# A change to a kernel

A Trainium2 kernel in raw Bass. Each change is traced through the code before it is run; then its result is given, and at the end why.

## The inputs

From the reference program:

~~~python
D_MODEL = 2048
BATCH = 1
SEQ = 512
DEPTH = 1
DEC_BATCH = 8
DEC_SEQ = 1
PAST_LEN = 2048
PAGE_SIZE = 128
N_HEADS = 16
N_KV_HEADS = 2
HEAD_DIM = 64
GROUP = N_HEADS // N_KV_HEADS
ATTN_WIDTH = N_HEADS * HEAD_DIM
KV_WIDTH = N_KV_HEADS * HEAD_DIM
WINDOW = 128
BLOCK = WINDOW
ROPE_THETA = 10000.0
CONV_WIDTH = D_MODEL // 2
CONV_K = 3
D_FF = 5632
PLE_DIM = 256
RMS_EPS = 1e-6
IN_COLS = ATTN_WIDTH + 2 * KV_WIDTH + 3 * CONV_WIDTH + 2 * D_MODEL
kernel_name = "hybrid_swa_sink_shortconv_convffn_step"
_drawn_inputs = setup_inputs
def setup_inputs(seed: int = 0) -> dict:
    key = jax.random.key(seed)
    ks = jax.random.split(key, 26)
    f32 = jnp.float32
    def nrm(k, shape, scale=1.0):
        return jax.random.normal(k, shape, f32) * scale
    def gain(k):
        return 1.0 + 0.05 * jax.random.normal(k, (DEPTH, D_MODEL), f32)
    return {
        "x_prompt": nrm(ks[0], (BATCH, SEQ, D_MODEL)),
        "x_sample": nrm(ks[1], (DEC_BATCH, DEC_SEQ, D_MODEL)),
        "state_attn_k": nrm(ks[2], (DEPTH, DEC_BATCH, WINDOW, N_KV_HEADS, HEAD_DIM)),
        "state_attn_v": nrm(ks[3], (DEPTH, DEC_BATCH, WINDOW, N_KV_HEADS, HEAD_DIM)),
        "state_conv": nrm(ks[4], (DEPTH, DEC_BATCH, CONV_K - 1, CONV_WIDTH)),
        "state_ffn_conv": nrm(ks[5], (DEPTH, DEC_BATCH, CONV_K - 1, D_FF)),
        "p_prompt": nrm(ks[6], (DEPTH, BATCH, SEQ, PLE_DIM)),
        "p_sample": nrm(ks[7], (DEPTH, DEC_BATCH, DEC_SEQ, PLE_DIM)),
        "norm_mix_pre": gain(ks[8]),
        "norm_mix_post": gain(ks[9]),
        "norm_ffn_pre": gain(ks[10]),
        "norm_ffn_post": gain(ks[11]),
        "w_in": nrm(ks[12], (DEPTH, D_MODEL, IN_COLS), D_MODEL ** -0.5),
        "attn_sinks": nrm(ks[13], (DEPTH, N_HEADS), 0.5),
        "conv_w": nrm(ks[14], (DEPTH, CONV_K, CONV_WIDTH), CONV_K ** -0.5),
        "w_attn_branch": nrm(ks[15], (DEPTH, ATTN_WIDTH, D_MODEL), ATTN_WIDTH ** -0.5),
        "w_conv_branch": nrm(ks[16], (DEPTH, CONV_WIDTH, D_MODEL), CONV_WIDTH ** -0.5),
        "b_gate": nrm(ks[17], (DEPTH, 2, D_MODEL), 0.02),
        "w_o": nrm(ks[18], (DEPTH, D_MODEL, D_MODEL), D_MODEL ** -0.5),
        "w_ffn_up": nrm(ks[19], (DEPTH, D_MODEL, 2 * D_FF), D_MODEL ** -0.5),
        "ffn_conv_w": nrm(ks[20], (DEPTH, CONV_K, D_FF), CONV_K ** -0.5),
        "ffn_conv_b": nrm(ks[21], (DEPTH, D_FF), 0.02),
        "w_ffn_down": nrm(ks[22], (DEPTH, D_FF, D_MODEL), D_FF ** -0.5),
        "w_ple": nrm(ks[23], (DEPTH, PLE_DIM, D_MODEL), PLE_DIM ** -0.5),
        "w_ple_gate": nrm(ks[24], (DEPTH, D_MODEL, D_MODEL), D_MODEL ** -0.5),
    }
def setup_inputs(seed=0):
    import zlib
    import numpy as np
    out = dict(_drawn_inputs(seed))
    spreads = {}
    factors = {'attn_sinks': 8.0, 'b_gate': 8.0, 'ffn_conv_b': 5.062}
    for name, (base, spread) in spreads.items():
        noise = np.random.default_rng([zlib.crc32(name.encode()), seed]).standard_normal(out[name].shape)
        drawn = base * np.exp(spread * noise) if base else spread * noise
        out[name] = __import__('jax').numpy.asarray(drawn.astype(out[name].dtype))
    for name, factor in factors.items():
        out[name] = (out[name] * factor).astype(out[name].dtype)
    return out
~~~

## The kernel

This version passes the check below. Parts that the changes do not touch are left out, as marked.

~~~python
from contextlib import ExitStack
import concourse.bass as bass
from concourse import mybir
import numpy as np
P = 128
D = 2048
KD = D // P
TP, TS = 512, 8
T = TP + TS
HALF = T // 2
HD, NH, NKV, GRP = 64, 16, 2, 8
KA = NH * HD // P
# ... lines 13 to 16 left out
BLK = 128
# ... lines 18 to 20 left out
KH = 8
U_Q, U_CONV, U_SIG = 2, 6, 18
U_O, N_O = 32, KD // 2
U_UP = U_O + KD // 2
U_DOWN = U_UP + KF
DOWN_NK = (8, 8, 6)
U_GATE = U_DOWN + 8 * 3
U_END = U_GATE + KD // 2
SETS = ((0, U_O, 8), (U_O, 8, 8), (U_UP, KF, 8),
        (U_DOWN, 8, 8), (U_DOWN + 8, 8, 8), (U_DOWN + 16, 8, 6), (U_GATE, 8, 8))
NBR = 2 * KD
PLAIN = (0, U_UP, U_GATE)
# ... lines 33 to 50 left out
def h_of(u, j, h=0):
    return 14 * u + 2 * j + h + (2 * NBR if u >= U_O else 0) + (NPH if u >= U_UP else 0)
# ... lines 53 to 62 left out
def build(nc, sstream, x_in, p_in, chan_in, sinkp_in, sinks_in, cstate_in, fstate_in,
# ... lines 64 to 67 left out
    with ExitStack() as ctx:
# ... lines 69 to 152 left out
        before = sub("before", [P, BLK])
# ... lines 154 to 174 left out
        pl_sb = [sub(f"pl_sb{i}", [P, 2, T]) for i in range(2)]
        xx_sb = [sub(f"xx_sb{i}", [P, 2, T]) for i in range(2)]
# ... lines 177 to 208 left out
        pair = [ctx.enter_context(nc.psum_tensor(f"pair{i}", [P, 2, 512], f32)) for i in range(4)]
# ... lines 210 to 236 left out
        S_GATE = len(SETS) - 1
# ... lines 238 to 289 left out
        def f_tile(t):
            c = min(t // 16, 2)
            upper, k = divmod(t - 16 * c, DOWN_NK[c])
# ... lines 293 to 309 left out
        def slot_free(eng, s, j):
            if s == 1 and j == 6:
                eng.wait_ge(v_used, BR_H + 2 * NBR)
            elif s:
                before = HOLDS[s - 1].index(HOLDS[s][j])
                eng.wait_ge(v_used, h_of(SETS[s][0] - 1, before, 1) + 1)
        def sem(name):
            return ctx.enter_context(nc.semaphore(name))
# ... lines 318 to 385 left out
        v_used = sem("v_used")
# ... lines 387 to 395 left out
        c11_out = sem("c11_out")
        c12_out = sem("c12_out")
        c21_out = sem("c21_out")
        c22_out = sem("c22_out")
# ... lines 400 to 404 left out
        h2_rdy = sem("h2_rdy")
# ... lines 406 to 421 left out
        pl_in = [sem(f"pl_in{i}") for i in range(2)]
        xx_in = [sem(f"xx_in{i}") for i in range(2)]
        sig_ready = sem("sig_ready")
        gated = sem("gated")
        x_out = sem("x_out")
# ... lines 427 to 431 left out
        def _(sp):
            def load(r, parts=(2, 0, 1, 3)):
                nk = DOWN_NK[2] if r_of(U_DOWN + 16) <= r < r_of(U_GATE) else KH
                for q in parts:
# ... lines 436 to 441 left out
                    elif r >= 2:
                        w, j = unit_of(r - 2), (5, 5, 4, 6)[q]
                        if w in PLAIN:
                            sp.wait_ge(v_used, h_of(w, 0) + (6, 14, 6, 14)[q])
                        elif in_fp32(w, j):
                            sp.wait_ge(v_used, h_of(w, j, 1) + 1)
# ... lines 448 to 451 left out
            def kv_piece(q, a, b, done):
                c = slice(a % KH * P, (a % KH + b - a) * P)
                sp.dma_start(s_raw[0][q][:, c], sstream[0, q, :, c]).then_inc(done, 16)
# ... lines 455 to 462 left out
            for dst, src in ((ident[:, :], ident_in),
# ... lines 464 to 466 left out
                sp.dma_start(dst, src).then_inc(tab_ready, 16)
            load(2)
            for dst, src in ((kold_out, kstate_in), (vold_out, vstate_in),
                             (cold_out, cst1_in), (fold_out, fst1_in)):
                sp.dma_start(dst, src).then_inc(copy_done, 16)
# ... lines 472 to 500 left out
            sp.wait_ge(v_used, h_of(u, 1, 1) + 1)
# ... lines 502 to 507 left out
            sp.wait_ge(v_used, h_of(u, 6, 1) + 1)
# ... lines 509 to 519 left out
            def product_done(u, j):
                sp.wait_ge(v_used, h_of(u, j, 1) + 1)
            PIECES = (("11", 0, 0), ("12", 0, 1), ("21", 1, 0), ("22", 1, 1))
            def x_piece(u, dram, n, slot):
                name, upper, half = PIECES[n]
# ... lines 525 to 533 left out
            def f_store(t):
                def forms(a):
                    return f_scr[a:a + 2, :, row, :].rearrange("n p t -> p n t")
                upper, k, row = f_tile(t)
# ... lines 538 to 610 left out
            def gate_in(i):
                if i == 0:
                    sp.wait_ge(v_used, h_of(U_GATE - 1, 6, 1) + 1)
                if i == 1:
                    sp.wait_ge(v_used, h_of(U_GATE + 1, 5, 1) + 1)
                    sp.wait_ge(o_rdy, 14 * S_GATE + 2 * low_order(S_GATE).index(5) + 2)
                    sp.wait_ge(t4_done, 2 * of_form(S_GATE) + 2)
# ... lines 618 to 621 left out
                sp.dma_start((pl_sb[i % 2] if i else pl_first)[:, :, :], ple_scr[:, 2 * i:2 * i + 2, :])\
                  .then_inc(pl_in[i % 2], 16)
                if i >= 3:
                    sp.wait_ge(x_out, 2 * i - 2)
                if i:
                    sp.dma_start(xx_sb[i % 2][:, :, :], x2_scr[:, 2 * i:2 * i + 2, :])\
                      .then_inc(xx_in[i % 2], 16)
            def gate_store(i):
                for n in range(2):
                    sp.wait_ge(x_out, 2 * i + n + 1)
# ... lines 632 to 656 left out
        def _(pe):
# ... lines 658 to 765 left out
            def bank_of(j, parity):
                a, b = banks[(parity, 3, parity, 2, parity, 3, parity)[j]]
                return pair[a][:, b, 0:HALF]
            def banks_free(s, u, j, parity):
                copies = 1 - earlier(u, s)
                if j == 0 and not (isinstance(u, int) and u < 2):
                    pe.wait_ge(c21_out, u - 1)
                if j == 1 and not (isinstance(u, int) and u == 0):
                    pe.wait_ge(c12_out, u)
                if j == 2:
                    pe.wait_ge(r1_out, u + copies)
                if j == 3 and not (isinstance(u, int) and u == 0):
                    pe.wait_ge(c11_out, u)
                if j == 4:
                    pe.wait_ge(r2_out, u + copies)
                if j == 5:
# ... lines 782 to 789 stand in the diff
                pe.wait_ge(sq_ready, KD + n + 1)
                for h in range(2):
                    mm = pe.matmul(pair[2][:, h, 0:HALF], ones[:, :],
                                   sq_x[n % 7][:, h * HALF:(h + 1) * HALF],
                                   start=n == 0, stop=False, skip_group_check=True)
                mm.then_inc(xsq_summed, 1)
            def rest_of_sum():
                pe.wait_ge(sq_added, KD - 1 + KD - 7)
                for h in range(2):
                    mm = pe.matmul(pair[2][:, h, 0:HALF], ones[:, :],
                                   sq_sum[:, h * HALF:(h + 1) * HALF],
                                   start=False, stop=True, skip_group_check=True)
                mm.then_inc(sum_ready, 1)
# ... lines 803 to 808 stand in the diff
                for k in range(nk * 2):
                    pe.wait_ge((h_rdy, None, u_rdy, None, None, None, xn_rdy)[s],
# ... lines 811 to 817 stand in the diff
                        for h in range(2):
                            src = (y_sb[:, k, h * HALF:(h + 1) * HALF] if s == S_GATE
                                   else x_half(k, h))
                            a, b = outs[h]
                            mm = pe.matmul(pair[a][:, b, 0:HALF],
                                           s_raw[r % 2][q][:, k % KH * P:(k % KH + 1) * P], src,
                                           start=k == 0, stop=k == nk * 2 - 1, skip_group_check=True)
                    if k >= 2:
                        mm.then_inc(v_used, 1)
                    if k in also:
                        also[k]()
            def raw_product(s, u, j, parity):
# ... lines 830 to 835 left out
                for h in range(2):
                    if j in (0, 3, 6):
                        pe.wait_ge(s_rdy[r % 2][{0: 0, 3: 1, 6: 3}[j]], need)
                    elif j == 1:
                        sum_ready_1(pe, u, h)
                    else:
                        pe.wait_ge({2: s2_done, 4: s3_done, 5: s4_done}[j],
                                   2 * (u - earlier(u)) + h + 1)
                    if 3 <= s <= 5:
                        pe.wait_ge(op_in[j], 16 * (s - 2 + (j < 4)))
                    elif j in (1, 2, 4, 6):
                        pe.wait_ge({1: t1_done, 2: t2_done, 4: t3_done, 6: t4_done}[j],
                                   2 * of_form(s) + h + 1)
                    w = w_src(u, j, h)
                    for kk in range(kh):
                        k = h * kh + kk
                        if s == 1 and is_first(u) and j in (0, 3, 5):
# ... lines 853 to 856 left out
                    mm.then_inc(v_used, 1)
            def first_unit(s):
                if SETS[s][0] in PLAIN:
# ... lines 860 to 870 left out
            def split_product(s, u, j, parity, weights):
# ... lines 872 to 876 left out
                for h in range(2):
# ... lines 878 to 880 left out
                    for kk in range(kh):
                        k = h * kh + kk
                        for n, (wt, r) in enumerate(((v_hi, hi), (v_hi, lo), (v_lo, hi))):
# ... lines 884 to 887 left out
                    mm.then_inc(v_used, 1)
            def unit(s, u, parity, also={}):
                u0 = SETS[s][0]
                late = s_of(u0 + 2, 0) - 14 * (u0 + 2)
                if -1 in also:
                    also[-1]()
                for j in range(7):
                    split_product(s, u, j, parity,
                                  lambda h: (14 * u + (2 * j + h + late + 1),
                                             (14 * parity + 2 * j + h + late) % 4))
# ... lines 898 to 916 left out
            def ple_tile(t):
# ... lines 918 to 920 left out
                if t == 1:
                    pe.wait_ge(c11_out, U_UP)
                    pe.wait_ge(c12_out, U_UP)
# ... lines 924 to 937 left out
                mm.then_inc(v_used if t % 2 else ple_done, 1)
# ... lines 939 to 942 left out
            def branch_step(m, p, n):
# ... lines 944 to 951 left out
                for h in range(2):
# ... lines 953 to 965 left out
                    mm.then_inc(v_used, 1)
# ... lines 967 to 992 left out
        def _(act):
# ... lines 994 to 1022 left out
            def v_high(n):
                if n >= len(SPLIT):
                    return
                if n >= 4:
                    act.wait_ge(v_used, used_by(n - 4) + 1)
# ... lines 1028 to 1038 left out
            def o_high(s, j):
                u0 = SETS[s][0]
                if s == 1:
                    act.wait_ge(v_used, BR_H + (NBR if j < 4 else 2 * NBR))
                elif s == 2 and j == 0:
                    act.wait_ge(v_used, PLE_H + NPH)
                elif s:
                    act.wait_ge(v_used, h_of(u0 - 1, j, 1) + 1)
# ... lines 1047 to 1050 left out
                if s == S_GATE and j == 6:
                    act.wait_ge(y_stored[0], 32)
                for h in range(2):
                    if 3 <= s <= 5:
                        act.wait_ge(op_in[j], 16 * (s - 2 + (j < 4)))
                    elif j in (1, 2, 4, 6):
                        act.wait_ge({1: t1_done, 2: t2_done, 4: t3_done, 6: t4_done}[j],
                                    2 * of_form(s) + h + 1)
                    else:
                        act.wait_ge((h_rdy, merged_ready, h2_rdy, None, None, None, xn_rdy)[s],
                                    (KD if s == S_GATE else 0) + (4 * h + 4 if j == 0 else KH + 4 * h + 4))
                    nc.scalar.activation(o_hi[j][:, halves(s, h), :], raw_of(s, j)[:, halves(s, h), :],
                                         ACT.Copy).then_inc(o_hi_rdy, 1)
            def copied(u, j, dst, done):
                act.wait_ge(v_used, h_of(u, j, 1) + 1)
                a, b = ((0, u % 2), (1, 1), (0, u % 2))[j]
                nc.scalar.activation(dst, pair[a][:, b, 0:HALF], ACT.Copy).then_inc(done, 1)
# ... lines 1068 to 1081 left out
            def early_unit(s, evac):
# ... lines 1083 to 1092 left out
                for n in range(4):
                    v_high(nxt + n)
                evac(u, 9)
                o_high(s, 5)
                evac(u, 11)
# ... lines 1098 to 1108 stand in the diff
                    o_high(s, j)
            def second_unit(s, evac):
                u = SETS[s][0] + 1
                nxt = s_of(u + 1, 0)
                for i in range(14):
# ... lines 1114 to 1119 left out
                    elif u - 1 in PLAIN:
                        if i == 1:
                            o_high(s, 5)
                        if u < U_GATE and i == 3:
# ... lines 1124 to 1126 left out
            def unit(u, evac, ahead=14):
                n = s_of(u, 0)
                for i in range(14):
# ... lines 1130 to 1132 left out
                    if u == U_GATE + 2 and i == 2:
                        o_high(S_GATE, 6)
            def by(s, evac, first=None, last=14):
# ... lines 1136 to 1139 left out
                else:
                    if u0 not in PLAIN:
# ... lines 1142 to 1145 left out
            def y_square(u, m):
# ... lines 1147 to 1150 left out
                act.wait_ge((c11_out, c22_out, c12_out, c21_out)[m], u + 1)
# ... lines 1152 to 1231 left out
            def h_evac(u, i):
                d, k = d_h[u % 2], kind(u)
                late = 7 if u == 1 else 0
# ... lines 1235 to 1265 left out
            def br_high(n, k):
                act.wait_ge(br_in[k // 2], 16 * n + 16)
                if n:
                    act.wait_ge(v_used, h_of(U_O - 1, 6, 1) + 1)
                nc.scalar.activation(br_hi(n, k), br_raw[n][:, k, :], ACT.Copy)\
                  .then_inc(br_hi_rdy, 1)
            for k in range(KA):
                if k == 0:
                    act.wait_ge(v_used, h_of(U_O - 1, 3, 1) + 1)
# ... lines 1275 to 1290 left out
            def ple_evac(t):
                if t % 2 == 0:
                    act.wait_ge(ple_done, t // 2 + 1)
                else:
                    act.wait_ge(v_used, PLE_H + t // 2 + 1)
                if t < 4:
                    act.wait_ge(v_used, h_of(U_UP - 1, 6, 1) + 1)
                nc.scalar.activation(two(ple_sb[:, t, :]), both((3, 1, 0)[t % 3]), ACT.Copy)\
                  .then_inc(ple_free, 1)
            def square_x(n):
                act.wait_ge(xn_rdy, n + 1)
                if n == 0:
                    act.wait_ge(v_used, h_of(U_UP - 1, 6, 1) + 1)
# ... lines 1304 to 1319 left out
            for n in range(11):
                for t in tiles_before.get(n, ()):
# ... lines 1322 to 1341 left out
            def tap(t):
                u = U_UP + t
                act.wait_ge(c11_out, u + 1)
                act.wait_ge(c12_out, u + 1)
# ... lines 1346 to 1349 left out
            def up_evac(u, i):
                t = u - U_UP
                z = fzb[u % 2]
                late = 6 if t == 1 else 0
                if i == late and t:
                    tap(t - 1)
                if i == (0 if is_first(u) else 1):
                    if t >= 2:
                        act.wait_ge(fconv_ready, t - 1)
                    copied(u, 0, z[:, 2:2 + HALF], r1_out)
                if i == 3:
# ... lines 1361 to 1367 stand in the diff
            act.wait_ge(x_stored[2], 16)
            act.wait_ge(x_stored[3], 16)
            act.wait_ge(x_stored[0], 16)
            plain_unit(2, fzb[0][:, 2:2 + HALF], fzb[0][:, 2 + HALF:2 + T], g_half[0][:, :],
                       f_low[:, 0, 0, :])
# ... lines 1373 to 1384 left out
            y_square(U_GATE - 1, 3)
            half_root(1, 0)
            warm(ACT.Sigmoid, 5)
            def d_of(u):
                return d_first if u == U_GATE else d_sb[u % 2]
            def sigmoid(u, n):
                act.wait_ge(c11_out if n == 0 else c22_out, u + 1)
                act.wait_ge(c12_out if n == 0 else c21_out, u + 1)
                d = d_of(u)
                nc.scalar.activation(d[:, n, :], d[:, n, :], ACT.Sigmoid).then_inc(sig_ready, 1)
            def gate_evac(u, i):
                g = u - U_GATE
                d = d_of(u)
                late = 3 if g == 1 else 0
                if i == late and g:
                    sigmoid(u - 1, 0)
                if i == 1 + late and g:
                    sigmoid(u - 1, 1)
                if i == (0 if is_first(u) else 1):
                    if g == 1:
                        act.wait_ge(x2_stored[0], 16)
                        act.wait_ge(o_rdy, 14 * S_GATE + 2)
                        act.wait_ge(t3_done, 2 * of_form(S_GATE) + 2)
                    if g == 2:
                        act.wait_ge(x_out, 2)
# ... lines 1410 to 1413 left out
                    copied(u, 1, d[:, 1, HALF:T], r5_out)
                if i == 5:
                    copied(u, 2, d[:, 0, HALF:T], r2_out)
            act.wait_ge(v_used, h_of(U_GATE - 1, 6, 1) + 1)
# ... lines 1418 to 1425 stand in the diff
                k = 0
                def done(self, ins):
                    ins.then_inc(dve_step, 1)
                    self.k += 1
                def wait(self):
                    dve.wait_ge(dve_step, self.k)
            st = Steps()
            def invert(roots):
                dve.wait_ge(root_rdy, roots)
                st.done(dve.reciprocal(rstd[:, :], rstd[:, :]))
            def half_invert(roots, h):
                dve.wait_ge(root_rdy, roots)
                half = rstd[:, h * HALF:(h + 1) * HALF]
                st.done(dve.reciprocal(half, half))
            for k in range(1, KD):
                dve.wait_ge(sq_ready, k + 1)
                if k == 1:
                    ins = dve.tensor_tensor(sqacc1[:, :], sq_a[0][:, :], sq_a[1][:, :], ALU.add)
                else:
                    dve.wait_ge(sq_added, k - 1)
                    ins = dve.tensor_tensor(sqacc1[:, :], sqacc1[:, :], sq_a[k % 2][:, :], ALU.add)
                ins.then_inc(sq_added, 1)
            invert(1)
            def h_row(k):
                dve.wait_ge(kv_used, k + 1)
                dve.tensor_tensor(x_tile(k), x_tile(k), two(rstd[:, :]), ALU.mult).then_inc(h_rdy, 1)
            def states():
                dve.wait_ge(tab_ready, 16 * 7)
                for nb, wcol, state, dst in ((KA, C_CONVW, cst_sb, cs_s), (KF, C_FCONVW, fst_sb, fs_s)):
                    if nb == KF:
                        dve.wait_ge(state_done, 1)
                    for j, o_ in ((0, dst), (1, cst_tmp)):
                        st.done(dve.tensor_tensor(
                            o_[:, 0:nb, :], state[:, :, :, j],
                            chan[:, wcol + nb * j:wcol + nb * (j + 1)].unsqueeze(2)
                            .to_broadcast([P, nb, TS]), ALU.mult))
                    st.wait()
                    dve.tensor_tensor(dst[:, 0:nb, :], dst[:, 0:nb, :], cst_tmp[:, 0:nb, :],
                                      ALU.add).then_inc(state_done, 1)
            def kv_evac(n):
                dve.wait_ge(kv_used, KD)
                dve.tensor_tensor(two((k_in, vT_sb)[n][:, :]), both(2 + n), two(rstd[:, :]), ALU.mult)\
                   .then_inc(kv_out, 1)
            def sine(r):
# ... lines 1470 to 1472 left out
                dve.tensor_tensor(rope_s[r % 2][:, :], rope_s[r % 2][:, :], sin[:, :], ALU.mult)\
                   .then_inc(rope_sin, 1)
            def cosine(r):
                src = d_h[(U_Q + r // 2) % 2][:, r % 2, :] if r < KA else k_in[:, :]
                dve.wait_ge(rope_in[r % 2], 64 * (r // 2 + 1))
                dve.tensor_tensor(src, src, cos[:, :], ALU.mult).then_inc(rope_cos, 1)
            def turn_q(r):
                src = d_h[(U_Q + r // 2) % 2][:, r % 2, :] if r < KA else k_in[:, :]
                dst = src if r < KA else kT_sb[:, BLK:BLK + T]
                dve.wait_ge(rope_cos, r + 1)
                dve.wait_ge(rope_sin, r + 1)
                dve.tensor_tensor(dst, src, rope_s[r % 2][:, :], ALU.add).then_inc(rope_done, 1)
# ... lines 1485 to 1498 left out
            def sample_max():
# ... lines 1500 to 1505 left out
                st.wait()
                dve.wait_ge(sample_act, 2)
                st.done(dve.tensor_reduce(sm[:, 0, :], ss_sb[:, :, :], AX.X, ALU.max))
                st.wait()
                st.done(dve.tensor_scalar(sm[:, 0, :], sm[:, 0, :], sinks[0:SR, :], None, ALU.max))
                st.wait()
# ... lines 1512 to 1515 left out
            def sample_prob():
                dve.wait_ge(sample_act, 4)
                st.done(dve.tensor_reduce(sm[:, 3, :], ss_sb[:, :, :], AX.X, ALU.add))
                st.wait()
                st.done(dve.tensor_tensor(sm[:, 3, :], sm[:, 3, :], sm[:, 2, :], ALU.add))
                st.wait()
                st.done(dve.reciprocal(sm[:, 4, :], sm[:, 3, :]))
                st.wait()
# ... lines 1524 to 1542 left out
            def shifts(n):
# ... lines 1544 to 1548 left out
                st.wait()
                st.done(dve.scalar_tensor_tensor(out=small[:, 0, 0:4], in0=small[:, 0, 0:4], scalar=SCALE,
                                                 in1=sk, op0=ALU.mult, op1=ALU.max))
                st.wait()
                st.done(dve.tensor_scalar(small[:, 1, 0:4], small[:, 0, 0:4], -1.0, None, ALU.mult))
                st.wait()
                dve.tensor_tensor(small[:, 2, 0:4], sk, small[:, 0, 0:4], ALU.subtract)\
                   .then_inc(m_ready, 1)
            def probabilities(n):
# ... lines 1558 to 1560 left out
                st.wait()
                st.done(dve.reciprocal(small[:, 5, 0:4], small[:, 3, 0:4]))
                st.wait()
                dve.tensor_tensor(s_sb[:, :, :], s_sb[:, :, :],
                                  small[:, 5, 0:4].unsqueeze(2).to_broadcast([P, 4, BLK]),
                                  ALU.mult).then_inc(prob_ready, 1)
            def turned(n):
# ... lines 1568 to 1570 left out
                for j in range(2):
                    dve.tensor_tensor(pT_sb[:, j, :, :], bank[3].rearrange("p (h s) -> p h s", h=4),
                                      half_of[:, j, :].unsqueeze(1).to_broadcast([P, 4, BLK]),
                                      ALU.mult).then_inc(pT_out, 1)
            def z_of(m):
                return d_h[(U_CONV + 3 * m + 1) % 2]
            def conv_z(m, n):
# ... lines 1578 to 1581 left out
                dve.tensor_tensor(z, z, d_h[(u + 1) % 2][:, n, :], ALU.mult).then_inc(z_rdy, 1)
# ... lines 1583 to 1594 left out
            def conv_tap0(m, n):
                j = 2 * m + n
                z, c = z_of(m)[:, n, :], cv[n]
                st.wait()
                dve.scalar_tensor_tensor(out=c[:, 2:TP], in0=z[:, 0:TP - 2], scalar=conv_w(0, j),
                                         in1=c[:, 2:TP], op0=ALU.mult, op1=ALU.add).then_inc(cv_rdy, 1)
            def conv_b(m, n):
# ... lines 1602 to 1606 left out
                dve.tensor_tensor(d, d, cv[n][:, :], ALU.mult).then_inc(b_rdy, 1)
# ... lines 1608 to 1611 left out
            def v_low(n):
# ... lines 1613 to 1618 left out
                if SPLIT[n][0] == "br":
                    ins = dve.scalar_tensor_tensor(out=v_lo[:, n % 4, 0:width], in0=src, scalar=0.5,
                                                   in1=high, op0=ALU.mult, op1=ALU.subtract)
                else:
                    ins = dve.tensor_tensor(v_lo[:, n % 4, 0:width], src, high, ALU.subtract)
# ... lines 1624 to 1630 left out
            def s1(u, h):
# ... lines 1632 to 1634 left out
                if u:
                    last = h if nk_of(u) == nk_of(u - 1) else 1
                    if is_second(u - 1) or is_first(u - 1) and u - 1 not in PLAIN:
                        dve.wait_ge(v_used, h_of(u - 1, 1, last) + 1)
# ... lines 1639 to 1650 left out
            def s2(u, h):
                if u >= U_END:
                    return
                if in_fp32(u, 0):
                    dve.wait_ge(v_used, h_of(u, 0, h) + 1)
# ... lines 1656 to 1658 left out
            def s4(u, h):
                loaded(u, 1)
                if in_fp32(u, 3):
                    dve.wait_ge(v_used, h_of(u, 3, h) + 1)
# ... lines 1663 to 1665 left out
            def rows_done(u, k):
                dve.wait_ge(v_used, h_of(u, 0) + max(k - 1, 1))
# ... lines 1668 to 1693 left out
            def o_low(s, j):
                if s == S_GATE and j == 5:
                    slot_free(dve, s, 5)
                for h in range(2):
                    if s < S_GATE or j not in (0, 3, 5):
                        u = SETS[s][0]
                        dve.wait_ge(v_used, h_of(u + 1 if in_fp32(u + 1, j) else u, j, h) + 1)
                    dve.wait_ge(o_hi_rdy, 14 * s + 2 * j + h + 1)
                    k = halves(s, h)
                    dve.tensor_tensor(lo_of(s, j)[:, k, :], raw_of(s, j)[:, k, :],
                                      o_hi[j][:, k, :].bitcast(f32), ALU.subtract).then_inc(o_rdy, 1)
# ... lines 1705 to 1707 left out
            def produced(u, j):
                dve.wait_ge(v_used, h_of(u, j, 1) + 1)
# ... lines 1710 to 1731 left out
            def h2_row(k):
                rows_done(U_UP, k)
                dve.tensor_tensor(x_tile(k), x_tile(k), two(rstd[:, :]), ALU.mult).then_inc(h2_rdy, 1)
# ... lines 1735 to 1762 left out
            def plain_unit(s):
                u = SETS[s][0]
                if s == 2:
                    for k in range(KH):
                        h2_row(k)
                    dve.wait_ge(h2_rdy, KH)
# ... lines 1769 to 1771 left out
                if s == 2:
                    for k in range(KH, KD):
                        h2_row(k)
                        if k == KH + 5:
                            dve.wait_ge(h2_rdy, KH + 4)
# ... lines 1777 to 1779 left out
                    dve.wait_ge(h2_rdy, KD)
# ... lines 1781 to 1787 left out
                if s == S_GATE:
                    o_low(s, 0)
            def second_unit(s, evac):
                u = SETS[s][0] + 1
                nxt = s_of(u + 1, 0)
                lows = {1: 3, 3: 1, 4: 5, 5: 2, 9: 4} if s == S_GATE else {2 * j + 1: j for j in range(6)}
                if s == 2:
                    lows = {1: 0, 3: 1, 5: 2, 13: 3}
                for i in range(14):
# ... lines 1797 to 1810 left out
                    if i in lows and i < 13:
                        o_low(s, lows[i])
# ... lines 1813 to 1816 left out
                    if i in lows and i == 13:
                        o_low(s, lows[i])
                evac(u, 13)
            def unit(u, evac, last):
# ... lines 1821 to 1826 left out
                for i in range(14):
                    if i in first:
                        evac(u, i)
                    if (u, i // 2, i % 2) in place and s_of(u, i // 2, i % 2) + 4 < n + ahead:
                        v_low(s_of(u, i // 2, i % 2) + 4)
                    if is_second(u) and i == 1:
# ... lines 1833 to 1840 stand in the diff
                        s4(u, i - 4)
                    if i in (8, 9) and u != U_O - 1 and u + 1 not in PLAIN:
                        s1(u + 1, i - 8)
                    if i in (10, 11) and u != U_O - 1 and u + 1 not in PLAIN:
                        s3(u + 1, i - 10)
# ... lines 1846 to 1849 left out
            def by(s, evac, first=None):
# ... lines 1851 to 1854 left out
                else:
                    if u0 in PLAIN:
# ... lines 1857 to 1862 left out
            def sums(u, i, d11, d12, d22):
                if i == 7:
                    produced(u, 3)
                    dve.wait_ge(r1_out, u + 1 - earlier(u))
                    dve.tensor_tensor(d11, y_bank, d11, ALU.add).then_inc(c11_out, 1)
                if i == 9:
                    produced(u, 4)
                    dve.wait_ge(r5_out, u + 1 - earlier(u))
                    dve.tensor_tensor(d22, x_bank(u), d22, ALU.add).then_inc(c22_out, 1)
                if i == 11:
                    produced(u, 5)
                    dve.wait_ge(r2_out, u + 1 - earlier(u))
                    dve.tensor_tensor(d12, z_bank, d12, ALU.add).then_inc(c12_out, 1)
            def add_square(u, m):
# ... lines 1877 to 1880 left out
                dve.tensor_tensor(sq_acc[:, half, :], sq_acc[:, half, :], sq_h[:, n % 2, :], ALU.add)\
                   .then_inc(sq_h_added, 1)
            def y_evac(adds, squares=False):
                def evac(u, i):
                    n = (u - U_O) if u < U_UP else (u - U_DOWN) % 8
                    ta, tb = y_sb[:, 2 * n, :], y_sb[:, 2 * n + 1, :]
                    d11, d12, d21, d22 = ta[:, 0:HALF], ta[:, HALF:T], tb[:, 0:HALF], tb[:, HALF:T]
                    if adds and i == 1:
                        produced(u, 0)
                        dve.tensor_tensor(d11, x_bank(u), d11, ALU.add).then_inc(r1_out, 1)
                    if adds and i == (2 if is_first(u) else 3):
                        produced(u, 1)
                        dve.tensor_tensor(d22, z_bank, d22, ALU.add).then_inc(r5_out, 1)
                    if adds and i == 5:
                        produced(u, 2)
                        dve.tensor_tensor(d12, x_bank(u), d12, ALU.add).then_inc(r2_out, 1)
# ... lines 1897 to 1908 left out
                    if i == 13:
                        produced(u, 6)
                        if adds:
                            dve.tensor_tensor(d21, x_bank(u), d21, ALU.add).then_inc(c21_out, 1)
# ... lines 1913 to 1994 left out
            st.wait()
# ... lines 1996 to 1999 left out
            def branch(m):
                dve.wait_ge(v_used, BR_H + 2 * m + 2)
# ... lines 2002 to 2004 left out
                if m < KD:
                    if m == 0:
                        dve.wait_ge(v_used, h_of(U_O - 1, 6, 1) + 1)
                    dve.scalar_tensor_tensor(out=row, in0=g, scalar=1.0, in1=both(2 + m % 2),
                                             op0=ALU.add, op1=ALU.mult).then_inc(br_free, 1)
                else:
                    if m > KD:
                        dve.wait_ge(merged_ready, t)
                    dve.scalar_tensor_tensor(out=two(ma_sb[:, :]), in0=g, scalar=1.0, in1=both(2 + m % 2),
                                             op0=ALU.add, op1=ALU.mult).then_inc(br_free, 1)
                    dve.wait_ge(br_free, m + 1)
                    dve.tensor_tensor(row, row, two(ma_sb[:, :]), ALU.add).then_inc(merged_ready, 1)
# ... lines 2017 to 2041 left out
            def new_x(gain, turn, after={}):
                def product(k):
                    dve.scalar_tensor_tensor(out=y_sb[:, k, :], in0=y_sb[:, k, :],
                                             scalar=chan[:, gain + k:gain + k + 1], in1=rstd[:, :],
                                             op0=ALU.mult, op1=ALU.mult).then_inc(xu_rdy, 1)
                def add(k):
# ... lines 2048 to 2064 left out
            st.wait()
            new_x(C_MIXPOST, 0, {2: lambda: v_low(PLE_S + 4), 4: lambda: v_low(PLE_S + 5),
                                 6: lambda: v_low(PLE_S + 6), 8: lambda: v_low(PLE_S + 7)})
            def late_row(n):
                dve.wait_ge(xn_rdy, n + 1)
                dve.tensor_scalar(x_tile(n), two(y_sb[:, n, :]), chan[:, C_FFNPRE + n:C_FFNPRE + n + 1],
                                  None, ALU.mult).then_inc(u_late, 1)
            def square_add(i):
# ... lines 2073 to 2081 left out
                dve.tensor_tensor(to, a, b, ALU.add).then_inc(sq_added, 1)
# ... lines 2083 to 2087 left out
            st.wait()
            def conv(t, step):
# ... lines 2090 to 2093 left out
                if step == 0:
                    if t == 0:
                        dve.wait_ge(u_late, 3)
                    dve.wait_ge(c11_out, U_UP + t + 1)
                    dve.wait_ge(c12_out, U_UP + t + 1)
# ... lines 2099 to 2104 left out
                if step == 1:
                    dve.wait_ge(conv_tap, t + 1)
                    dve.scalar_tensor_tensor(out=fcv[:, 0:TP], in0=z[:, 1:TP + 1], scalar=w(1),
                                             in1=fcv[:, 0:TP], op0=ALU.mult, op1=ALU.add)\
                       .then_inc(conv_step, 1)
                if step == 2:
                    dve.wait_ge(conv_step, 2 * t + 2)
                    dve.scalar_tensor_tensor(out=fcv[:, 0:TP], in0=z[:, 2:TP + 2], scalar=w(2),
                                             in1=fcv[:, 0:TP], op0=ALU.mult, op1=ALU.add)\
                       .then_inc(fconv_ready, 1)
            def f_out(t):
# ... lines 2116 to 2121 left out
                if t == 0:
                    st.done(dve.tensor_tensor(ge[:, :], ge[:, :], rstd[:, :], ALU.mult))
                    st.wait()
                upper, k, _ = f_tile(t)
# ... lines 2126 to 2128 left out
                elif uppers(t):
                    dve.wait_ge(up_stored, 48 * uppers(t))
                dst = fo if upper else f_low[:, k, :, :]
                if t:
                    dve.tensor_tensor(dst[:, 0, :], ge[:, 0:HALF], x_bank(u), ALU.mult)\
                       .then_inc(c21_out, 1)
                else:
                    dve.tensor_tensor(dst[:, 0, :], ge[:, 0:HALF], dst[:, 0, :], ALU.mult)\
                       .then_inc(f_first, 1)
                dve.wait_ge(c22_out, u + 1)
                dve.tensor_tensor(dst[:, 1, :], ge[:, HALF:T], g_half[t % 2][:, :], ALU.mult)\
                   .then_inc(f_ready, 1)
            def form(t, j):
                upper, k, _ = f_tile(t)
                if not upper:
# ... lines 2144 to 2156 left out
                       .then_inc(forms_rdy, 1)
                if j == 4:
                    dve.wait_ge(low_stored, 16 * lowers(t))
                    dve.tensor_tensor(b11, f_diff[:, 0, :], b11, ALU.subtract).then_inc(forms_rdy, 1)
# ... lines 2161 to 2167 stand in the diff
                    dve.wait_ge(c12_out, U_UP + 1)
                    dve.tensor_tensor(first, first, rstd[:, :], ALU.mult).then_inc(u_late, 1)
                if t == 1:
# ... lines 2171 to 2177 stand in the diff
                if t != 1:
                    sums(u, i, z[:, 2:2 + HALF], z[:, 2 + HALF:2 + T], g_half[u % 2][:, :])
            dve.wait_ge(pool_set, 7)
            by(2, up_evac)
# ... lines 2182 to 2195 left out
            st.wait()
            new_x(C_FFNPOST, 1)
            dve.wait_ge(xn_rdy, 2 * KD)
            def d_of(u):
                return d_first if u == U_GATE else d_sb[u % 2]
            def gate_mul(u, n):
                i = u - U_GATE
                d, pl = d_of(u), pl_sb[u % 2] if i else pl_first
                dve.wait_ge(sig_ready, 2 * i + n + 1)
                dve.wait_ge(pl_in[i % 2], 16 * (i // 2 + 1))
                dve.tensor_tensor(d[:, n, :], d[:, n, :], pl[:, n, :], ALU.mult).then_inc(gated, 1)
            def gate_add(u, n):
                i = u - U_GATE
                d = d_of(u)
                if i:
                    dve.wait_ge(xx_in[i % 2], 16 * ((i + 1) // 2))
                xx = xx_sb[u % 2][:, n, :] if i else y_sb[:, n, :]
                dve.wait_ge(gated, 2 * i + n + 1)
                dve.tensor_tensor(d[:, n, :], d[:, n, :], xx, ALU.add).then_inc(x_out, 1)
            def gate_evac(u, i):
                d = d_of(u)
                if u > U_GATE:
                    muls, adds = ((6, 7), (10, 11)) if u == U_GATE + 1 else ((1, 2), (3, 6))
                    if i in muls:
                        gate_mul(u - 1, muls.index(i))
# ... lines 2221 to 2233 stand in the diff
            pool.memset(eps, EPS).then_inc(pool_set, 1)
            pool.memset(kT_sb[:, 0:BLK], 0.0).then_inc(pool_set, 1)
            pool.memset(v_tok[:, 0, :], 0.0).then_inc(pool_set, 1)
            pool.wait_ge(h_rdy, KD)
# ... lines 2238 to 2240 left out
            def half_turn(r):
                u = U_Q + r // 2
                if r < KA:
                    for n in ((c11_out, c12_out), (c22_out, c21_out))[r % 2]:
# ... lines 2245 to 2285 left out
            def add_first_sum(u):
# ... lines 2287 to 2290 left out
                if in_fp32(w, 1):
                    pool.wait_ge(v_used, h_of(w, 1, 1) + 1)
# ... lines 2293 to 2299 left out
                pool.dma_start(s_one[:, 0:n], sstream[r_of(u), 3, :, 0:n], accum_op=ALU.add).then_inc(s1_dma, 16)
# ... lines 2301 to 2314 left out
def kernel(**inputs):
# ... lines 2316 to 2337 left out
    lower, upper = range(KH), range(KH, 2 * KH)
# ... lines 2339 to 2389 left out
    outs = dict(y=(KD, P, T), kT=(P, BLK + TS), vT=(P, BLK + TS), ctail=(P, KA, TS + 2),
# ... lines 2391 to 2418 left out
~~~

## The check

Each version is built for the chip and then run in the instruction-level simulator with its race detector on. The run must end, and the outputs must be finite and agree with the reference within bounds. A version can fail by a data race, a semaphore race, a deadlock, NaN or inf, wrong values, a read of memory that it has not written, or a refusal by the build. The simulator fills memory that was never written with NaN and refuses most reads of bytes that still belong to an earlier tile.

## Change 1, to the kernel above

~~~diff
--- before.py
+++ after.py
@@ -782,8 +782,10 @@
                     pe.wait_ge(r5_out, u + copies)
                 if j == 6:
                     pe.wait_ge(c22_out, u + 1)
-                if isinstance(u, int) and u - 1 in PLAIN and j in (0, 3):
-                    pe.wait_ge(c11_out if j == 0 else c22_out, u)
+                if isinstance(u, int) and u - 1 in PLAIN and j == 3:
+                    pe.wait_ge(c22_out, u)
+                if isinstance(u, int) and u == 1 and j == 0:
+                    pe.wait_ge(c11_out, u)
             def x_sum(n):
                 if n == 0:
                     pe.wait_ge(root_rdy, 3)
@@ -803,6 +805,7 @@
             def plain_unit(s, also={}):
                 u, _, nk = SETS[s]
                 r = r_of(u)
+                upper = ((3, 0) if u else (0, 1), (1, 1))
                 if u:
                     for e in (c11_out, c12_out, c22_out, c21_out):
                         pe.wait_ge(e, u)
@@ -811,7 +814,7 @@
                                (KD if s == S_GATE else 0) + (min(k + 1, KD - 2) if s == 2 else k + 1))
                     if s == 2 and k >= KD - 2:
                         pe.wait_ge(u_late, k - KD + 3)
-                    for n, outs in enumerate((((0, 1), (1, 1)), ((0, 0), (1, 0)))):
+                    for n, outs in enumerate((upper, ((0, 0), (1, 0)))):
                         q = 2 * n + k // KH
                         if k % KH == 0:
                             pe.wait_ge(s_rdy[r % 2][q], 16 * (r // 2 + 1))
@@ -1098,11 +1101,11 @@
                 o_high(s, 6)
             def plain_unit(s, d11, d12, d22, d21):
                 u = SETS[s][0]
-                early = 1 if s == 2 else 5
+                early = {0: 5, 2: 1, S_GATE: 3}[s]
                 for j in range(early):
                     o_high(s, j)
                 act.wait_ge(v_used, h_of(u, 6, 1) + 1)
-                for dst, (a, b), done in ((d11, (0, 1), c11_out), (d12, (1, 1), c12_out),
+                for dst, (a, b), done in ((d11, (3, 0) if u else (0, 1), c11_out), (d12, (1, 1), c12_out),
                                           (d22, (1, 0), c22_out), (d21, (0, 0), c21_out)):
                     nc.scalar.activation(dst, pair[a][:, b, 0:HALF], ACT.Copy).then_inc(done, 1)
                 for j in range(early, 2 if s == 2 else 5):
@@ -1361,7 +1364,7 @@
                     if t >= 2:
                         act.wait_ge(f_ready, t - 1)
                     copied(u, 1, g_half[u % 2][:, :], r5_out)
-                if i == 4 + late and t:
+                if i == (12 if t == 2 else 4 + late) and t:
                     gelu(t - 1)
                 if i == 5:
                     copied(u, 2, z[:, 2 + HALF:2 + T], r2_out)
@@ -1418,8 +1421,16 @@
             d = d_first
             plain_unit(S_GATE, d[:, 0, 0:HALF], d[:, 0, HALF:T], d[:, 1, HALF:T], d[:, 1, 0:HALF])
             by(S_GATE, gate_evac)
-            sigmoid(U_END - 1, 0)
-            sigmoid(U_END - 1, 1)
+            def last_sigmoids():
+                u = U_END - 1
+                d = d_of(u)
+                act.wait_ge(c22_out, u + 1)
+                nc.scalar.activation(d[:, 1, HALF:T], d[:, 1, HALF:T], ACT.Sigmoid).then_inc(sig_ready, 1)
+                sigmoid(u, 0)
+                act.wait_ge(v_used, h_of(u, 6, 1) + 1)
+                nc.scalar.activation(d[:, 1, 0:HALF], pair[0][:, u % 2, 0:HALF], ACT.Sigmoid)\
+                  .then_inc(sig_ready, 1)
+            last_sigmoids()
         @block.vector
         def _(dve):
             class Steps:
@@ -1833,8 +1844,8 @@
                         o_low(set_of(u), 4)
                     if is_second(u) and i == 13:
                         o_low(set_of(u), 5)
-                    if u == U_UP + 2 and i in (1, 3, 5):
-                        o_low(2, 4 + i // 2)
+                    if u == U_UP + 2 and i in (2, 6, 8):
+                        o_low(2, {2: 4, 6: 5, 8: 6}[i])
                     elif is_second(u - 1) and u != U_UP + 2 and i == (5 if u > U_GATE else 1):
                         o_low(set_of(u), 6)
                     if i in (4, 5):
@@ -2161,7 +2172,7 @@
             def up_evac(u, i):
                 t = u - U_UP
                 z = fzb[u % 2]
-                late = 7 if t == 1 else 0
+                late = {1: 7, 2: 9}.get(t, 0)
                 if t == 1 and i == 5:
                     first = fzb[0][:, 2:2 + T]
                     dve.wait_ge(c11_out, U_UP + 1)
@@ -2171,7 +2182,7 @@
                     sums(u, i, z[:, 2:2 + HALF], z[:, 2 + HALF:2 + T], g_half[u % 2][:, :])
                 if t and late <= i <= late + 2:
                     conv(t - 1, i - late)
-                if t and i == (11 if t == 1 else 6):
+                if t and i == {1: 11, 2: 13}.get(t, 6):
                     f_out(t - 1)
                 if t and i in (5, 7, 8, 9):
                     form(t - 1, {5: 1, 7: 2, 8: 6, 9: 4}[i])
@@ -2221,13 +2232,30 @@
                     if i in adds:
                         gate_add(u - 1, adds.index(i))
                 sums(u, i, d[:, 0, 0:HALF], d[:, 0, HALF:T], d[:, 1, HALF:T])
-                if i == 13:
+                if i == 13 and u < U_END - 1:
                     produced(u, 6)
                     dve.tensor_copy(d[:, 1, 0:HALF], x_bank(u)).then_inc(c21_out, 1)
             by(S_GATE, gate_evac)
-            for n in range(2):
-                gate_mul(U_END - 1, n)
-                gate_add(U_END - 1, n)
+            def last_half(a, b, sigmoids):
+                u = U_END - 1
+                d, pl, xx = d_of(u)[:, 1, a:b], pl_sb[u % 2][:, 1, a:b], xx_sb[u % 2][:, 1, a:b]
+                dve.wait_ge(sig_ready, sigmoids)
+                st.done(dve.tensor_tensor(d, d, pl, ALU.mult))
+                st.wait()
+                return dve.tensor_tensor(d, d, xx, ALU.add)
+            def last_rows():
+                u = U_END - 1
+                i = u - U_GATE
+                dve.wait_ge(pl_in[i % 2], 16 * (i // 2 + 1))
+                dve.wait_ge(xx_in[i % 2], 16 * ((i + 1) // 2))
+                st.done(last_half(HALF, T, 2 * i + 1))
+                d = d_of(u)[:, 0, :]
+                dve.wait_ge(sig_ready, 2 * i + 2)
+                st.done(dve.tensor_tensor(d, d, pl_sb[u % 2][:, 0, :], ALU.mult))
+                st.wait()
+                dve.tensor_tensor(d, d, xx_sb[u % 2][:, 0, :], ALU.add).then_inc(x_out, 1)
+                last_half(0, HALF, 2 * i + 3).then_inc(x_out, 1)
+            last_rows()
         @block.gpsimd
         def _(pool):
             pool.memset(ones[:, :], 1.0).then_inc(pool_set, 1)
~~~

### Trace

1. Hunks in order.
- `banks_free`: the extra j=0 wait on `c11_out` now applies only to u=1; j=3 keeps `c22_out`.
- PE and ACT `plain_unit`: for u>0 the d11 product moves from bank (0,1) to (3,0).
- ACT `plain_unit`: `early` for the gate set drops from 5 to 3.
- ACT `up_evac`: `gelu(1)` moves to i=12 of the t=2 unit.
- ACT tail: `last_sigmoids` makes three increments of `sig_ready` and reads PSUM directly.
- DVE: `o_low(2, 4..6)` moves from i=1,3,5 to i=2,6,8.
- DVE `up_evac`: at t=2, `conv(1)` runs at i=9..11 and `f_out(1)` at 13.
- DVE tail: the last `c21_out` copy is gone; `last_rows` replaces the mul/add loop.

2. Numbers. U_UP=40, KF=5632/128=44, U_DOWN=84, U_GATE=108, U_END=116, T=520, HALF=260. Both later plain units (40, 108) are even, so their successors 41 and 109 have parity 1.

3. Does unit 41 still need c11 before j=0? Its target is (0,1), as `copied` reads with `(0, u%2)`. Unit 40 no longer writes (0,1), and writes (3,0), (1,1), (1,0), (0,0). Unit 41 j=1 on (1,1) waits `c12_out` ≥ 41, and j=3 waits `c11_out` and `c22_out` ≥ 41. Unit 42 j=0 on (0,0) waits `c21_out` ≥ 41. For unit 1 the old bank (0,1) is covered by the new `u == 1 and j == 0` wait. The bank side closes.

4. Could ACT's and DVE's `c11_out` increments now be unordered? DVE's increment for 41 is in `sums` at i=7, after `produced(u, 3)`. PE issues that j=3 product only after `c11_out` ≥ 41, which needs ACT's increment. Order kept, and the same holds at 109.

5. Who held (3,0) before unit 40? `ple_evac` reads `both((3, 1, 0)[t % 3])`, so t=15 is the last PLE user of pair 3, while t=14 used pair 0 and t=13 pair 1. `plain_unit(2)` writes (3,0) at k=0 after the four c waits (≥40) and `u_rdy` ≥ 1. None of these printed waits names `ple_free`. The old code overwrote both banks of pair 0, so some ordering through t=14 had to exist; whether it also covers t=15 sits in lines left out (the end of the PLE phase and the `u_rdy` producer). Earlier `branch` readers of pair 3 are over by then: their merged rows feed set 1. This stays an unproved edge, not a demonstrated race.

6. Who held (3,0) before unit 108? Split units use pairs 0 and 1 only. If the square sums of the down phase used pair 3, their last read feeds `half_root`, then `rstd`. `new_x` multiplies by all of `rstd[:, :]` before `xn_rdy`, and PE waits `xn_rdy` ≥ 17 for its first gate product. Chained.

7. `early` map: keys 0, 2 and S_GATE=6 match the plain sets. For the gate, o_high 0..2 run first, then four evacuations, then 3 and 4, so `o_hi_rdy` order is unchanged. The `v_used` wait before the evacuations needs only unit 108, whose operands are raw. No cycle.

8. Unit 42, `o_low` moves. Product j=4 starts at i=8 with its low part now at i=2; j=5 at i=10, low part at 6; j=6 at i=12, low part at 8. Before i=8, DVE waits at most for `produced(u, 3)` at i=7. No awaited product lies ahead of its own operand. The order 4, 5, 6 leaves the counts intact.

9. Unit 42, delayed chain. `tap(1)` remains at i=0. DVE `conv(1, 0..2)` at 9, 10, 11 reads `fzb[1]`; the live unit fills `fzb[0]`. Step 2 raises `fconv_ready` to 2, ACT gelu follows at 12, `f_out(1)` at 13. Unit 41 has the same spacing: 7..9, 10, 11. `fzb[1]` is refilled in unit 43 after `fconv_ready` ≥ 2, and `g_half[1]` after `f_ready` ≥ 2. `sums` of unit 42 writes `g_half[0]`, not the half that `f_out(1)` reads.

10. Is the late `f_out(1)` a cycle? It reads bank (0,1), which unit 43 j=0 overwrites; PE waits `c21_out` ≥ 42, which is `f_out(1)` itself. Unit 42 j=0 needs only 41, given by unit 40. DVE reaches i=13 without needing unit 43's products on the printed lines. Could SP hold a needed load behind the store of tile 1? Those calls are left out, but `f_out(0)` already sits at i=11 of unit 41, past the `s1` of its next unit, and the passing code ran that shape.

11. `form(1, ...)` runs at i=5..9, now before `f_out(1)`. `f_tile(1)` gives upper=0, k=1; the branch body after `if not upper:` is left out. Unit 41 likewise calls `form(0, ...)` at 5..9 before `f_out(0)` at 11, both being lower tiles, so neither depends on the order.

12. ACT tail, u=115, i=7, `d_sb[1]`. Earlier gates give `sig_ready` = 14. The upper half of row 1 waits `c22_out` ≥ 116 → 15. `sigmoid(u, 0)` waits c11 and c12 → 16. The last waits `v_used` for j=6, reads (0,1) (115%2=1) and writes `d[:, 1, 0:HALF]` → 17. The old path was a bare copy, so the value matches. ScalarE may read PSUM and write SBUF. DVE's last read of that bank was `c22_out`, which PE awaits before j=6. `c21_out` now stops at 115; the only later user would be a unit past the end.

13. DVE tail. `pl_in[1]` ≥ 64: loads i=1,3,5,7 give 64. `xx_in[1]` ≥ 64: the same four. Row 1 upper takes 15, row 0 takes 16, row 1 lower takes 17, matching ACT's order. The Trainium skill's Vector page says the drain does not make a same-engine read-after-write safe; each multiply is followed by `st.wait()` before its add, which closes that.

14. Does the store see both halves? `x_out` is 14 beforehand; row 0 gives 15, row 1's lower half 16. `gate_store(7)` waits 15 and 16. The upper add increments `dve_step` through the outer `st.done`, and later `st.wait()` calls include it, so it is complete before 16. `gated` stays at 14, and only `gate_add` is shown waiting on it.

15. Weighing: counts, banks and the two shifted pipelines close. The riskiest new access is PE's first write of (3,0) in unit 40 against `ple_evac(15)`. The deciding wait is unseen, and the printed lines prove no fault. For the gate's use of that bank, `xn_rdy` closes it. The forecast is a pass, with a data race on pair 3 as the main alternative.

Verdict before the run: it passes the check (chance of passing: 80 in 100).

### Result

The version failed with a data race.

~~~text
RaceCondition: Single-core race (core 0)
READ(raw4_60) without proper synchronization with prior op WRITE(raw4_60) which is DVE instruction #1558, but this READ is only synchronized with DVE instructions through #1556.
Prior Instruction I-23424 : DVE TensorTensor wait:S[v_used]>=633 out=[dt.float32@raw4_60_set:[[8320, 128], [2080, 2], [1, 260]]] in=[dt.float32@raw4_60_set:[[8320, 128], [2080, 2], [1, 260]], dt.float32@rstd_160_set:[[520, 128], [1, 520]]] op=AluOpType.mult  update:S[h2_rdy]++1
Current Instruction I-9806 :  PE Matmult wait:S[s_rdy10]>=416 out=[dt.float32@pair0_set+512:[[1024, 128], [1, 260]]] in=[dt.float32@raw4_60_set:[[8320, 128], [1, 260]], dt.float32@s_raw10_53_set:[[1024, 128], [1, 128]]] start_tensor_calc=True stop_tensor_calc=False tile_size=(128, 128) tile_position=(0, 0) 
~~~

## Trying a fix

The reader is unit 41's j=0 product on PE: `pair0_set+512` is bank (0,1), the left operand is `s_raw[1][0]`, and the moving operand is a row half of `raw4_60`. The writer, DVE #1558, is an `h2_row` that scales `x_tile(k)` in place, incrementing `h2_rdy`; PE is ordered only through #1556. The removed wait, `c11_out` >= 41, carried this ordering as well as the bank's. ACT `plain_unit(2)` runs `o_high(2, 0)` before the c11 copy, and its second half waits `h2_rdy` >= 8. Dropping j=0 for u=41 left weights and banks awaited, but no scaled rows. PE needs eight rows before j=0. Waiting on `h2_rdy` directly leaves the bank freedom intact. Unit 109 likely needs nothing: PE's gate plain unit already waits `xn_rdy` to 32.

~~~diff
--- before.py
+++ after.py
@@ -787,4 +787,6 @@
                 if isinstance(u, int) and u == 1 and j == 0:
                     pe.wait_ge(c11_out, u)
+                if isinstance(u, int) and u == U_UP + 1 and j == 0:
+                    pe.wait_ge(h2_rdy, KH)
             def x_sum(n):
                 if n == 0:
~~~

The count of 8 covers `h2_row(0)` to `h2_row(7)`, the rows that j=0 reads. Those rows need only unit 40's early products, and ACT's old path required the same count, so no cycle arises. Later products of unit 41 keep their `c12_out`, `c11_out` and form waits. The main risk is a second fault further on, in the delayed `f_out(1)` chain or the new tail, which this run may never have reached. A pass is more likely than not. Chance of passing: 82 in 100.

The patched version passed the check.

The run confirms that PE's wait for eight `h2_rdy` increments closes the reported race and builds no deadlock; the patched version was not run on a chip. It cures the fault: the missing order is supplied directly and unit 41's j=0 stays free of the `c11_out` wait. It gives up a start of j=0 ahead of the row scaling, which was never a correct one. The count of 8 stands before both halves of j=0. ACT's `o_high(2, 0)` waits for 4 rows before its first half and 8 before its second, so "PE needs eight rows before j=0" is probably stricter than the first half requires; the lines that set `kh` and the operand are left out. The view of unit 109 was marked as likely; the patched version still runs its j=0 without the `c11_out` wait, and the simulator raised no race there.

## Why change 1 failed

A semaphore wait orders everything that the signalling engine had itself waited for before the increment, in SBUF as well as in PSUM. That follows from ACT's program order, and it alone protected j=0 before the change.

The other waits that the printed lines show for j=0 do not replace it: `s_rdy` concerns weights, and `c21_out` ≥ 40 is met before unit 40 begins.

On a chip the engines are unsynchronised without a semaphore, as the Trainium skill's overview says. PE could read unscaled or half-updated rows; how often DVE would lag that far is not run.

The trace in hindsight. Step 3 failed. It asked "Does unit 41 still need c11 before j=0?", checked only who reads and writes the banks, and closed the bank side without asking what else the removed wait ordered. The assumption was that `c11_out` protected PSUM alone.

Step 4 looked at the `c11_out` increments, and step 7 at `o_high` order, without tying either to `h2_rdy`.

The alternative fault in steps 5 and 15, `ple_evac(15)` against the first write of (3,0), is not borne out: the patched version keeps those lines and the simulator raised no race. The weighing in step 15, "counts, banks and the two shifted pipelines close", left operands out. Its remark that "the printed lines prove no fault" holds at most for pair 3: for the change as a whole they show `h2_row` scaling rows in place, and ACT's `o_high` before the evacuations as the edge that was lost. That j=0 reads those rows stands in lines left out, among them `raw_of`; the race message names one of them as its operand. Step 15 was also wrong to forecast a pass and to call the write of (3,0) the riskiest new access.

To carry over. When a semaphore wait is dropped, list everything the signalling engine had done or waited for before that increment, and check that each of those events on which the consumer's operands and destination depend is still ordered by another wait, its own or one earlier in the consumer's program. Operands rescaled in place between two units deserve special care.
